# Placement of the first two projection units' output buffer, and the Pool engine's waits before that space is used again

A Trainium2 kernel in raw Bass, reviewed for correctness before it was run.

## The reference

~~~python
import math
import jax
import jax.numpy as jnp
from jax import lax
import numpy as np
D_MODEL = 2048
BATCH = 1
SEQ = 512
DEPTH = 1
DEC_BATCH = 8
DEC_SEQ = 1
PAST_LEN = 256
PAGE_SIZE = 128
HEAD_DIM = 128
N_HEADS = D_MODEL // 256
N_KV = N_HEADS // 4
GQA_R = N_HEADS // N_KV
D_NSA = N_HEADS * HEAD_DIM
D_GM = D_MODEL // 2
SGU_GROUPS = D_GM // 128
SGU_GW = D_GM // SGU_GROUPS
CHUNK = 128
CMP_LEN = 32
CMP_STRIDE = 16
SEL_LEN = 64
N_SEL = 16
WINDOW = 512
N_BUCKETS = 32
MAX_DIST = 128
D_FF = 4 * D_MODEL
QBLOCK = 128
EPS = 1e-6
NEG = -1e30
FORCE = 1e6
N_IN = 2 * D_GM + D_NSA + 3 * 2 * N_KV * HEAD_DIM + 3 * N_HEADS + 2 * D_MODEL
kernel_name = 'hybrid_gmlp_nsa_decode_step'
def rmsnorm(x, g):
    xf = x.astype(jnp.float32)
    y = xf * lax.rsqrt(jnp.mean(xf * xf, axis=-1, keepdims=True) + EPS)
    return y.astype(x.dtype) * g
def t5_bucket(rel):
    n = jnp.maximum(rel, 0)
    max_exact = N_BUCKETS // 2
    nf = jnp.maximum(n, 1).astype(jnp.float32)
    large = max_exact + (jnp.log(nf / max_exact) / math.log(MAX_DIST / max_exact)
                         * (N_BUCKETS - max_exact)).astype(jnp.int32)
    large = jnp.minimum(large, N_BUCKETS - 1)
    return jnp.where(n < max_exact, n, large)
def masked_softmax(s, mask):
    s = jnp.where(mask, s.astype(jnp.float32), NEG)
    p = jax.nn.softmax(s, axis=-1)
    return jnp.where(mask, p, 0.0)
def split_in(z):
    kvw = 2 * N_KV * HEAD_DIM
    sizes = (2 * D_GM, D_NSA, kvw, kvw, kvw, 3 * N_HEADS, D_MODEL, D_MODEL)
    cuts = [int(c) for c in np.cumsum(sizes)[:-1]]
    return jnp.split(z, cuts, axis=-1)
def project(x, g_mix_norm, w_in, g_sgu, g_q):
    B, T = x.shape[:2]
    z = rmsnorm(x, g_mix_norm) @ w_in
    uv, q, kvc, kvs, kvw, g_nsa, g_a, g_b = split_in(z)
    uv = jax.nn.gelu(uv)
    u = uv[..., :D_GM]
    v = rmsnorm(uv[..., D_GM:], g_sgu)
    q = rmsnorm(q.reshape(B, T, N_KV, GQA_R, HEAD_DIM), g_q) * (HEAD_DIM ** -0.5)
    rows = lambda a: a.reshape(B, T, 2, N_KV, HEAD_DIM)
    gates = jax.nn.sigmoid(g_nsa).reshape(B, T, N_KV, GQA_R, 3)
    return u, v, q, rows(kvc), rows(kvs), rows(kvw), gates, g_a, g_b
def spatial_gate(u, v, w_sgu, b_sgu):
    B, NCH, Tc = v.shape[:3]
    mask = jnp.tril(jnp.ones((Tc, Tc), dtype=bool))
    wm = jnp.where(mask, w_sgu[:, :Tc, :Tc], 0.0)
    vg = v.reshape(B, NCH, Tc, SGU_GROUPS, SGU_GW)
    s = jnp.einsum('gts,bnsgc->bntgc', wm, vg) + b_sgu[:, :Tc].T[:, :, None]
    return u * s.reshape(B, NCH, Tc, D_GM)
def compress(k, w, pos):
    B, L = k.shape[:2]
    r = CMP_LEN // CMP_STRIDE
    n = (L - CMP_LEN) // CMP_STRIDE + 1
    seg = k[:, :(n + r - 1) * CMP_STRIDE].reshape(B, n + r - 1, CMP_STRIDE, N_KV, HEAD_DIM)
    w_seg = w.reshape(r, CMP_STRIDE, HEAD_DIM, HEAD_DIM)
    p_seg = pos.reshape(r, CMP_STRIDE, 1, HEAD_DIM)
    out = jnp.einsum('bnsgd,sde->bnge', seg[:, 0:n] + p_seg[0], w_seg[0])
    for m in range(1, r):
        out = out + jnp.einsum('bnsgd,sde->bnge', seg[:, m:m + n] + p_seg[m], w_seg[m])
    return out
def nsa_keys(kvc, kvs, g_k, pos_cmp_k, w_cmp_k, pos_cmp_v, w_cmp_v):
    kc = rmsnorm(compress(kvc[:, :, 0], w_cmp_k, pos_cmp_k), g_k[0])
    vc = compress(kvc[:, :, 1], w_cmp_v, pos_cmp_v)
    c_end = jnp.arange(kc.shape[1]) * CMP_STRIDE + (CMP_LEN - 1)
    B, L = kvs.shape[:2]
    ns = -(-L // SEL_LEN)
    kvs = jnp.pad(kvs, ((0, 0), (0, ns * SEL_LEN - L), (0, 0), (0, 0), (0, 0)))
    to_blocks = lambda a: jnp.transpose(a.reshape(B, ns, SEL_LEN, N_KV, HEAD_DIM), (0, 3, 1, 2, 4))
    ks = to_blocks(rmsnorm(kvs[:, :, 0], g_k[1]))
    vs = to_blocks(kvs[:, :, 1])
    return kc, vc, c_end, ks, vs
def overlap(nc, ns):
    i = jnp.arange(nc)[:, None] * CMP_STRIDE
    j = jnp.arange(ns)[None, :] * SEL_LEN
    return ((i < j + SEL_LEN) & (i + CMP_LEN > j)).astype(jnp.float32)
def nsa_block(q, q_pos, gates, kc, vc, c_end, ks, vs, kw, vw, kw_pos, rel_bias):
    B, Tq = q.shape[:2]
    bt = rel_bias.reshape(N_BUCKETS, N_KV, GQA_R)
    rel_c = q_pos[:, None] - c_end[None, :]
    bias_c = jnp.transpose(bt[t5_bucket(rel_c)], (2, 3, 0, 1))
    s_c = jnp.einsum('btgrd,bcgd->bgrtc', q, kc) + bias_c
    p_c = masked_softmax(s_c, rel_c >= 0)
    o_c = jnp.einsum('bgrtc,bcgd->btgrd', p_c.astype(vc.dtype), vc)
    ns = ks.shape[2]
    n_pick = min(N_SEL, ns)
    imp = jnp.einsum('bgrtc,cj->bgtj', p_c, overlap(kc.shape[1], ns))
    blk = jnp.arange(ns)[None, :]
    cur = (q_pos // SEL_LEN)[:, None]
    forced = (blk == 0) | (blk == cur) | (blk == cur - 1)
    eligible = blk * SEL_LEN <= q_pos[:, None]
    imp = jnp.where(forced, FORCE, jnp.where(eligible, imp, -1.0))
    _, idx = lax.top_k(imp, n_pick)
    bi = jnp.arange(B)[:, None, None, None]
    gi = jnp.arange(N_KV)[None, :, None, None]
    k_sel = ks[bi, gi, idx]
    v_sel = vs[bi, gi, idx]
    k_pos = idx[..., None] * SEL_LEN + jnp.arange(SEL_LEN)
    rel_s = q_pos[None, None, :, None, None] - k_pos
    bias_s = jnp.moveaxis(jnp.transpose(bt, (1, 0, 2))[gi[..., None], t5_bucket(rel_s)], -1, 2)
    s_s = jnp.einsum('btgrd,bgtnsd->bgrtns', q, k_sel) + bias_s
    p_s = masked_softmax(s_s.reshape(B, N_KV, GQA_R, Tq, -1),
                         (rel_s >= 0).reshape(B, N_KV, 1, Tq, -1))
    o_s = jnp.einsum('bgrtk,bgtkd->btgrd', p_s.astype(vs.dtype),
                     v_sel.reshape(B, N_KV, Tq, -1, HEAD_DIM))
    rel_w = q_pos[:, None] - kw_pos[None, :]
    mask_w = (rel_w >= 0) & (rel_w < WINDOW) & (kw_pos[None, :] >= 0)
    bias_w = jnp.transpose(bt[t5_bucket(rel_w)], (2, 3, 0, 1))
    s_w = jnp.einsum('btgrd,bkgd->bgrtk', q, kw) + bias_w
    p_w = masked_softmax(s_w, mask_w)
    o_w = jnp.einsum('bgrtk,bkgd->btgrd', p_w.astype(vw.dtype), vw)
    return gates[..., 0:1] * o_c + gates[..., 1:2] * o_s + gates[..., 2:3] * o_w
def merge_ffn(x, o_a, o_b, g_a, g_b, w_proj_gmlp, w_proj_nsa, w_out, g_mlp_norm, w_up, w_down):
    mix = jax.nn.sigmoid(g_a) * (o_a @ w_proj_gmlp) + jax.nn.sigmoid(g_b) * (o_b @ w_proj_nsa)
    x = x + mix @ w_out
    hm = rmsnorm(x, g_mlp_norm)
    return x + jnp.square(jax.nn.relu(hm @ w_up)) @ w_down
def layer_prompt(x, rel_bias, g_mix_norm, w_in, g_sgu, w_sgu, b_sgu, g_q, g_k, pos_cmp_k, w_cmp_k,
                 pos_cmp_v, w_cmp_v, w_proj_gmlp, w_proj_nsa, w_out, g_mlp_norm, w_up, w_down):
    B, T = x.shape[:2]
    u, v, q, kvc, kvs, kvw, gates, g_a, g_b = project(x, g_mix_norm, w_in, g_sgu, g_q)
    n_ch = T // CHUNK
    o_a = spatial_gate(u.reshape(B, n_ch, CHUNK, D_GM), v.reshape(B, n_ch, CHUNK, D_GM),
                       w_sgu, b_sgu).reshape(B, T, D_GM)
    kc, vc, c_end, ks, vs = nsa_keys(kvc, kvs, g_k, pos_cmp_k, w_cmp_k, pos_cmp_v, w_cmp_v)
    pad = ((0, 0), (WINDOW, 0), (0, 0), (0, 0))
    kw = jnp.pad(rmsnorm(kvw[:, :, 0], g_k[2]), pad)
    vw = jnp.pad(kvw[:, :, 1], pad)
    def query_block(qb):
        t0 = qb * QBLOCK
        cut = lambda a, n: lax.dynamic_slice_in_dim(a, t0, n, axis=1)
        return nsa_block(cut(q, QBLOCK), t0 + jnp.arange(QBLOCK), cut(gates, QBLOCK), kc, vc, c_end,
                         ks, vs, cut(kw, WINDOW + QBLOCK), cut(vw, WINDOW + QBLOCK),
                         t0 - WINDOW + jnp.arange(WINDOW + QBLOCK), rel_bias)
    o_b = lax.map(query_block, jnp.arange(T // QBLOCK))
    o_b = jnp.moveaxis(o_b, 0, 1).reshape(B, T, D_NSA)
    y = merge_ffn(x, o_a, o_b, g_a, g_b, w_proj_gmlp, w_proj_nsa, w_out, g_mlp_norm, w_up, w_down)
    return y, kvc, kvs, kvw[:, T - min(WINDOW, T):], v[:, ((T - 1) // CHUNK) * CHUNK:]
def layer_sample(x, cache_c, cache_s, win_buf, page_table, rel_bias, g_mix_norm, w_in, g_sgu, w_sgu,
                 b_sgu, g_q, g_k, pos_cmp_k, w_cmp_k, pos_cmp_v, w_cmp_v, w_proj_gmlp, w_proj_nsa,
                 w_out, g_mlp_norm, w_up, w_down):
    B, T = x.shape[:2]
    u, v, q, kvc, kvs, kvw, gates, g_a, g_b = project(x, g_mix_norm, w_in, g_sgu, g_q)
    o_a = spatial_gate(u[:, None], v[:, None], w_sgu, b_sgu).reshape(B, T, D_GM)
    gather = lambda cache: cache[page_table].reshape(B, -1, 2, N_KV, HEAD_DIM)
    full_c = jnp.concatenate([gather(cache_c), kvc], axis=1)
    full_s = jnp.concatenate([gather(cache_s), kvs], axis=1)
    kc, vc, c_end, ks, vs = nsa_keys(full_c, full_s, g_k, pos_cmp_k, w_cmp_k, pos_cmp_v, w_cmp_v)
    nb = win_buf.shape[1]
    full_w = jnp.concatenate([win_buf, kvw], axis=1)
    kw = rmsnorm(full_w[:, :, 0], g_k[2])
    vw = full_w[:, :, 1]
    o_b = nsa_block(q, PAST_LEN + jnp.arange(T), gates, kc, vc, c_end, ks, vs, kw, vw,
                    PAST_LEN - nb + jnp.arange(nb + T), rel_bias).reshape(B, T, D_NSA)
    y = merge_ffn(x, o_a, o_b, g_a, g_b, w_proj_gmlp, w_proj_nsa, w_out, g_mlp_norm, w_up, w_down)
    return y, kvc, kvs, full_w[:, nb + T - min(WINDOW, PAST_LEN + T):], v
def setup_inputs(seed: int = 0) -> dict:
    key = jax.random.key(seed)
    ks = jax.random.split(key, 32)
    n_pages = PAST_LEN // PAGE_SIZE
    n_pool = (5 * DEC_BATCH * n_pages) // 4
    win_buf = min(WINDOW, PAST_LEN)
    nrm = lambda k, shape, scale: jax.random.normal(k, shape, jnp.float32) * scale
    gain = lambda k, shape: 1.0 + 0.02 * jax.random.normal(k, shape, jnp.float32)
    page_table = jax.random.permutation(ks[0], n_pool)[:DEC_BATCH * n_pages]
    page_table = page_table.reshape(DEC_BATCH, n_pages).astype(jnp.int32)
    return {
        'x_prompt': nrm(ks[1], (BATCH, SEQ, D_MODEL), 1.0),
        'x_sample': nrm(ks[2], (DEC_BATCH, DEC_SEQ, D_MODEL), 1.0),
        'cache_cmp_kv': nrm(ks[3], (DEPTH, n_pool, PAGE_SIZE, 2, N_KV, HEAD_DIM), 1.0),
        'cache_sel_kv': nrm(ks[4], (DEPTH, n_pool, PAGE_SIZE, 2, N_KV, HEAD_DIM), 1.0),
        'state_win_kv': nrm(ks[5], (DEPTH, DEC_BATCH, win_buf, 2, N_KV, HEAD_DIM), 1.0),
        'page_table': page_table,
        'rel_bias': nrm(ks[6], (N_BUCKETS, N_HEADS), 0.5),
        'g_mix_norm': gain(ks[7], (DEPTH, D_MODEL)),
        'w_in': nrm(ks[8], (DEPTH, D_MODEL, N_IN), D_MODEL ** -0.5),
        'g_sgu': gain(ks[9], (DEPTH, D_GM)),
        'w_sgu': nrm(ks[10], (DEPTH, SGU_GROUPS, CHUNK, CHUNK), 0.5 * CHUNK ** -0.5),
        'b_sgu': 1.0 + nrm(ks[11], (DEPTH, SGU_GROUPS, CHUNK), 0.1),
        'g_q': gain(ks[12], (DEPTH, HEAD_DIM)),
        'g_k': gain(ks[13], (DEPTH, 3, HEAD_DIM)),
        'pos_cmp_k': nrm(ks[14], (DEPTH, CMP_LEN, HEAD_DIM), 0.1),
        'w_cmp_k': nrm(ks[15], (DEPTH, CMP_LEN, HEAD_DIM, HEAD_DIM), (CMP_LEN * HEAD_DIM) ** -0.5),
        'pos_cmp_v': nrm(ks[16], (DEPTH, CMP_LEN, HEAD_DIM), 0.1),
        'w_cmp_v': nrm(ks[17], (DEPTH, CMP_LEN, HEAD_DIM, HEAD_DIM), (CMP_LEN * HEAD_DIM) ** -0.5),
        'w_proj_gmlp': nrm(ks[18], (DEPTH, D_GM, D_MODEL), D_GM ** -0.5),
        'w_proj_nsa': nrm(ks[19], (DEPTH, D_NSA, D_MODEL), D_NSA ** -0.5),
        'w_out': nrm(ks[20], (DEPTH, D_MODEL, D_MODEL), D_MODEL ** -0.5),
        'g_mlp_norm': gain(ks[21], (DEPTH, D_MODEL)),
        'w_up': nrm(ks[22], (DEPTH, D_MODEL, D_FF), D_MODEL ** -0.5),
        'w_down': nrm(ks[23], (DEPTH, D_FF, D_MODEL), D_FF ** -0.5),
    }
def reference(x_prompt, x_sample, cache_cmp_kv, cache_sel_kv, state_win_kv, page_table, rel_bias,
              g_mix_norm, w_in, g_sgu, w_sgu, b_sgu, g_q, g_k, pos_cmp_k, w_cmp_k, pos_cmp_v, w_cmp_v,
              w_proj_gmlp, w_proj_nsa, w_out, g_mlp_norm, w_up, w_down):
    x_p, x_s = x_prompt, x_sample
    outs = [[] for _ in range(8)]
    for l in range(DEPTH):
        lw = (g_mix_norm[l], w_in[l], g_sgu[l], w_sgu[l], b_sgu[l], g_q[l], g_k[l], pos_cmp_k[l],
              w_cmp_k[l], pos_cmp_v[l], w_cmp_v[l], w_proj_gmlp[l], w_proj_nsa[l], w_out[l],
              g_mlp_norm[l], w_up[l], w_down[l])
        x_p, pc, ps, pw, pv = layer_prompt(x_p, rel_bias, *lw)
        x_s, sc, ss, sw, sv = layer_sample(x_s, cache_cmp_kv[l], cache_sel_kv[l], state_win_kv[l],
                                           page_table, rel_bias, *lw)
        for lst, a in zip(outs, (pc, ps, pw, pv, sc, ss, sw, sv)):
            lst.append(a)
    p_cmp, p_sel, p_win, p_v, s_cmp, s_sel, s_win, s_v = [jnp.stack(a) for a in outs]
    return (x_p, x_s, p_cmp, p_sel, p_win, p_v, s_cmp, s_sel, s_win, s_v)
_drawn_inputs = setup_inputs
def setup_inputs(seed=0):
    import zlib
    import numpy as np
    out = dict(_drawn_inputs(seed))
    spreads = {}
    factors = {'g_mix_norm': 2.73,
     'g_sgu': 2.832,
     'g_q': 8.0,
     'g_k': 8.0,
     'pos_cmp_k': 8.0,
     'g_mlp_norm': 3.158}
    for name, (base, spread) in spreads.items():
        noise = np.random.default_rng([zlib.crc32(name.encode()), seed]).standard_normal(out[name].shape)
        drawn = base * np.exp(spread * noise) if base else spread * noise
        out[name] = jnp.asarray(drawn.astype(out[name].dtype))
    for name, factor in factors.items():
        out[name] = (out[name] * factor).astype(out[name].dtype)
    return out
~~~

## The kernel before

This version failed with a data race:

~~~text
RaceCondition: Single-core race (core 0)
WRITE(x_two_72) without proper synchronization with prior op WRITE(x_two_72) which is Activation instruction #36, but this WRITE is only synchronized with Activation instructions through #35.
Prior Instruction I-8824 : ACT Activation out=[dt.float32@x_two_72_set+4160:[[8320, 128], [1, 520]]] in=[dt.float32@x_raw_71_set+4160:[[8320, 128], [1, 520]], 0, 1, 0] func=ActivationFunctionType.Square  update:S[x_squared]++1
Current Instruction I-11297 : DVE TensorCopy wait:S[chunk_done]>=7 out=[dt.float32@x_two_72_set+4160:[[8320, 128], [1, 520]]] in=[dt.float32@mm_set:[[2048, 128], [512, 2], [1, 260]]]  update:S[first_read]++1
~~~

Parts that the change does not touch are left out, as marked.

~~~python
from contextlib import ExitStack, contextmanager
import numpy as np
import concourse.bass as bass
from concourse import mybir
F32 = mybir.dt.float32
F32R = mybir.dt.float32r
I32 = mybir.dt.int32
ALU = mybir.AluOpType
ACT = mybir.ActivationFunctionType
P = 128
D_MODEL, SEQ, DEC, PAST, PAGE = 2048, 512, 8, 256, 128
HD, NH, NKV, REP = 128, 8, 2, 4
D_GM, GRP, D_FF = 1024, 8, 8192
CMP_LEN, STRIDE = 32, 16
N_POOL = 20
EPS = 1e-6
NEG = -1e30
NB = 32
TOK = SEQ + DEC
HT = TOK // 2
KT = D_MODEL // P
CH = 4
CK = KT // CH
CW = CK * P
MB = D_MODEL // P
NCH = SEQ // P
NPG = PAST // PAGE
U_CMP, U_KV, U_Q, U_VU, U_GATE = 0, 4, 12, 20, 36
U_PROJ = U_GATE + 2 * MB
U_OUT = U_PROJ + MB
U_FF = U_OUT + MB
UNITS = U_FF
G_FF = 4 * P
NG = D_FF // G_FF
KP = KT // 2
BW = KP * P
NP = 7
A_HALF = NP * HT
B11, T4, B21, B22, T1, T3, T2 = range(NP)
TIMES = (B11, B21, T2, T1, T3, B22, T4)
FRESH = (True, True, False, True, False, False, False)
U0, D0, D1, U1, D2, D3 = range(6)
UPS = (U0, U1)
TILE_OF = {D0: 0, D1: 1, D2: 2, D3: 3}
COUNTS = ("e", "used", "copied", "c21", "read", "sums")
U_COUNTS = (NP, NP, 4, 1, 3, 4)
D_COUNTS = (4, 2 * NP, 8, 2, 3, 3)
FIRST_TOTAL = tuple(2 * u for u in U_COUNTS)
BODY_TOTAL = tuple(2 * u + 4 * d for u, d in zip(U_COUNTS, D_COUNTS))
RING_FIRST = (0, 1, 2) * 4 + (0, 1)
RING_BODY = (2, 0, 1, 2, 0, 1, 2, 0, 1, 2, 0, 1, 2, 0, 1, 2, 1, 0, 1, 2, 0, 1, 2, 0, 1, 2, 0, 2, 1, 0)
RING_LAST = (2, 0, 1, 2, 0, 2, 1, 0, 2, 1, 0, 2, 1, 2, 0, 1)
D_FREE = (4, 6, 14, 12)
D_ENTRY = (0, 0, 1, 2, 3, 3, 2)
D_SIDE = (0, 1, 0, 0, 0, 1, 1)
SLOTS = {U0: (0, 1, 3, 2), U1: (1, 0, 3, 2), D0: (1, 3), D1: (0, 2), D2: (0, 3), D3: (1, 2)}
SLOTS_LAST = {D0: (0, 3), D1: (1, 2), D2: (0, 3), D3: (1, 2)}
PHASE = {U0: 0, D0: 1, D1: 1, U1: 2, D2: 3, D3: 3}
# ... lines 59 to 118 left out
X_PIECES = ((0, 1), (1, 2), (2, CK), (CK, 6), (6, 2 * CK), (2 * CK, 3 * CK), (3 * CK, KT))
FIRST_W = {0: (0, 0, 1), 2: (2, 0, 1), 3: (0, 1, 2), 4: (2, 1, 2), 5: (1, 0, 2), 6: (3, 0, 2)}
L_ALL = SEQ + DEC * PAST
W_ALL = L_ALL // STRIDE
KVT_W = L_ALL + CMP_LEN
W_PROMPT = (SEQ - CMP_LEN) // STRIDE + 1
W_SAMPLE = (PAST - CMP_LEN) // STRIDE + 1
W_USED = W_ALL
CJ = 8
NREL = 640
N_GATE = 3 * NH
X_SEL, X_WIN = 32, 64
X_ROWS = X_WIN + 1
def seen(i):
    return (P * (i + 1) - CMP_LEN) // STRIDE + 1
class Steps:
    def __init__(self, eng, sem):
        self.eng, self.sem, self.n, self.local = eng, sem, 0, 0
    def did(self, ins):
        ins.then_inc(self.sem, 1)
        self.local += 1
        self.n = self.n + 1
        self.eng.wait_ge(self.sem, self.n)
    @contextmanager
    def loop(self, first, last, per):
        with self.eng.Fori(first, last) as i:
            before, start = self.local, self.n
            self.n = start + (i - first) * per
            yield i
            assert self.local - before == per, (self.local - before, per)
        self.local = before + per * (last - first)
        self.n = start + per * (last - first)
def build(nc, t):
    with ExitStack() as ctx:
        def sem(name):
            return ctx.enter_context(nc.semaphore(name))
        def dram(name, shape):
            return nc.dram_tensor(name, shape, F32).ap()
        base = nc.sbuf_base + (-nc.sbuf_base) % 64
        top = [base]
        def at(name, shape, offset, dt=F32):
            assert offset % 32 == 0, name
            size = 4 * int(np.prod(shape[1:]))
            assert offset + size <= nc.sbuf_usable_end, (name, offset + size - nc.sbuf_usable_end)
            return nc.alloc_sbuf_tensor_at(name, shape, dt, offset=offset)
        def new(name, shape, dt=F32):
            o = top[0]
            size = 4 * int(np.prod(shape[1:]))
            top[0] = o + size + (-size) % 32
            return at(name, shape, o, dt)
        w_raw = new("w_raw", [P, 4, 2 * CW])
        w_hi = new("w_hi", [P, CH, CW], F32R)
        w_lo = new("w_lo", [P, CH, CW], F32R)
        f0 = top[0]
        ones = new("ones", [P, P])
        gains = new("gains", [P, 48])
        small = new("small", [P, 192])
        f1 = top[0]
        ident = new("ident", [P, P])
        z = new("z", [P, 2, TOK])
        na = new("na", [P, TOK])
        nr = new("nr", [P, TOK])
        nq = new("nq", [P, TOK])
        rstd = new("rstd", [P, TOK])
        f2 = top[0]
        a_hi = new("a_hi", [P, KT, TOK], F32R)
        a_lo = new("a_lo", [P, KT, TOK], F32R)
        g_mix = gains[:, 0:16]
        g_mlp = gains[:, 16:32]
        g_sgu = gains[:, 32:40]
        g_q = gains[:, 40:41]
        g_k = gains[:, 41:44]
        g_qs = gains[:, 44:45]
        mx = small[:, 0:3]
        mn = small[:, 4:7]
        ls = small[:, 8:11]
        rl = small[:, 12:15]
        k_ss = small[:, 16:24]
        k_a = small[:, 24:32]
        k_r = small[:, 32:40]
        k_q = small[:, 40:48]
        k_rs = small[:, 48:56]
        minus_half = small[:, 56:64]
        w00 = small[:, 64:72]
        v_new = small[:, 80:112].rearrange("p (s b) -> p s b", s=4)
        gs_row = small[0:NH, 112:136].rearrange("p (b j) -> p b j", b=DEC)
        vs_tmp = small[:, 136:144]
        qm = small[:, 144:160].rearrange("p (g h) -> p g h", g=NKV)
        zone = top[0]
        q_t = new("q_t", [P, NH, TOK])
        k_t = new("k_t", [P, 4, TOK])
        v_row = new("v_row", [P, 4, NCH, HD])
        kc_t = new("kc_t", [P, NKV, W_USED])
        vc_t = new("vc_t", [P, NKV, W_USED])
        vc_p = new("vc_p", [P, NKV, HD])
        gates = new("gates", [P, NCH + 1, N_GATE])
        r1 = top[0]
        kv_t = new("kv_t", [P, 4, STRIDE, W_ALL + 2])
        r1_end = top[0]
        x_raw = at("x_raw", [P, KT, TOK], r1)
        x_two = at("x_two", [P, KT, TOK], zone)
        z_first = x_two[:, 2 * CH:2 * CH + 2, :]
        u_t = at("u_t", [P, GRP, TOK], r1)
        v_t = at("v_t", [P, GRP, TOK], r1 + 4 * GRP * TOK)
        r1b = r1 + 8 * GRP * TOK
        ks_t = at("ks_t", [P, NKV, PAST + 4], r1b)
        kw_t = at("kw_t", [P, NKV, PAST + 4], r1b + 2080)
        sp = at("sp", [NH, 3, PAST + 4], r1b + 4160)
        p_s = at("p_s", [P, SEQ], r1b)
        p_w = at("p_w", [P, SEQ], r1b + 2048)
        p_c = at("p_c", [P, 32], r1b + 4096)
        assert r1b + 8192 <= r1_end
        r2 = top[0]
        w_cmp = new("w_cmp", [P, 2, CJ, HD])
        pages = new("pages", [P, 2, NPG, 512])
        r2_end = top[0]
        stage = at("stage", [P, 4, 512], r2 + 8192)
        vx_s = at("vx_s", [X_ROWS, NKV, HD], r2)
        pt_s = at("pt_s", [P, 64], r2 + 3072)
        junk = at("junk", [P, 8, HD], r2 + 4096)
        wm = at("wm", [P, GRP, P], r2)
        b_bc = at("b_bc", [P, GRP, P], r2 + 4096)
        pt_sel = at("pt_sel", [P, NCH, P], r2 + 8192)
        pt_win = at("pt_win", [P, NCH, P], r2 + 10240)
        pt_cmp = at("pt_cmp", [P, P], r2 + 12288)
        r3 = top[0]
        sq = new("sq", [P, TOK])
        acc_v = new("acc_v", [P, TOK])
        wg_parts = at("wg_parts", [P, KT, 2 * N_GATE], r2 + 8192, F32R)
        wg_raw = at("wg_raw", [P, KT, N_GATE], r2 + 8192 + 3072)
        gz = at("gz", [P, NCH + 1, N_GATE], r2 + 8192 + 4608)
        g_t = at("g_t", [2 * N_GATE, TOK], r2 + 8192 + 5120)
        v_g = at("v_g", [P, TOK], r3)
        vr_g = new("vr_g", [P, NCH, P])
        toep = new("toep", [P, SEQ])
        q_h = new("q_h", [P, SEQ])
        oh = at("oh", [NB + 1, NREL], r2)
        rb = at("rb", [NB + 1, NH], r2 + 4 * NREL)
        rel_row = at("rel_row", [NH, NREL], r2 + 4 * NREL + 64)
        vx_t = new("vx_t", [P, NKV, X_ROWS])
        rel_s = new("rel_s", [NH, PAST + 4])
        table = new("table", [1, DEC * NPG], I32)
        g_in = at("g_in", [P, 2, 2, TOK], zone + 4 * NH * TOK)
        at_t = at("at_t", [P, KP, 2 * A_HALF], f2, F32R)
        x_home = at("x_home", [P, KP - 1, 2 * A_HALF], f2)
        o1 = f2 + 4 * (KP - 1) * 2 * A_HALF
        b_hi = at("b_hi", [P, KT, TOK], o1, F32R)
        b_lo = at("b_lo", [P, KT, TOK], o1 + 4 * KT * TOK, F32R)
        o2 = o1 + 8 * KT * TOK
        acc_x = at("acc_x", [P, TOK], o2)
        x2_14 = at("x2_14", [P, TOK], o2 + 4 * TOK)
        x2_15 = at("x2_15", [P, TOK], f2 - 8 * TOK - 32)
        x_sq = at("x_sq", [P, TOK], f2 - 4 * TOK - 32)
        ops = at("ops", [P, NP, HT], f1)
        hid = [at(f"hid{r}", [P, 4, HT], o1 + 4 * 2 * A_HALF + 16 * HT * r) for r in range(2)]
        t_sum = at("t_sum", [P, 3, HT], o1 + 8 * A_HALF + 32 * HT)
        o3 = o1 + 8 * A_HALF + 44 * HT + 16
        fb_mid = at("fb_mid", [P, 2, 2 * A_HALF], o3, F32R)
        o4 = o3 + 16 * A_HALF
        y_mid = at("y_mid", [P, 4, 4 * HT], o4)
        ops_15 = at("ops_15", [P, NP, HT], o3)
        nx = at("nx", [P, 4, TOK], o3 + 4 * A_HALF + 16)
        r_ff = at("r_ff", [P, TOK], f0)
        w_hi2 = at("w_hi2", [P, 2, CW], f0 + 4 * TOK, F32R)
        w_sum = at("w_sum", [P, BW], f0 + 4 * TOK + 4 * BW)
        w_lo2 = at("w_lo2", [P, 2, CW], f0 + 4 * TOK + 8 * BW, F32R)
        assert f0 + 4 * TOK + 8 * BW == f2 - 8 * TOK - 32
        w_lo_first = at("w_lo_first", [P, 2, CW], o3 + 4 * A_HALF + 16 + 16 * TOK, F32R)
        cell = at("cell", [P, 8], f2 - 32)
        fb_end = at("fb_end", [P, 2, 2 * A_HALF], f2, F32R)
        t_end = at("t_end", [P, 3, HT], f2 + 16 * A_HALF)
        y_end = at("y_end", [P, 4, 4 * HT], f2 + 16 * A_HALF + 12 * HT + 16)
        y_old = at("y_old", [P, 2, 2, 2, HT], f2 + 16 * A_HALF + 76 * HT + 16)
        ca, cb, cm = na, nr, nq
        mm = nc.alloc_psum_tensor("mm", [P, 4, 512], F32)
        aux = nc.alloc_psum_tensor("aux", [P, 4, 512], F32)
        rel_d = dram("rel_d", [NH, NREL])
        toep_d = dram("toep_d", [NH, P, SEQ])
        gate_d = dram("gate_d", [DEC, N_GATE])
        merge_d = dram("merge_d", [2 * MB, P, TOK])
        raw_loaded = [sem(f"raw_loaded{n}") for n in range(4)]
        hi_split = sem("hi_split")
        lo_split = sem("lo_split")
        chunk_done = sem("chunk_done")
        mm_read = sem("mm_read")
        a_ready = sem("a_ready")
        b_ready = sem("b_ready")
        act_hi = sem("act_hi")
        act_src = sem("act_src")
        x_loaded = [sem(f"x_loaded{n}") for n in range(len(X_PIECES))]
        first_loaded = [sem(f"first_loaded{u}") for u in range(2)]
        gains_loaded = sem("gains_loaded")
        consts_loaded = sem("consts_loaded")
        consts_set, ones_set = sem("consts_set"), sem("ones_set")
        cell_set = sem("cell_set")
        x_squared = sem("x_squared")
        x_added = sem("x_added")
        first_read = sem("first_read")
        squared = sem("squared")
        summed = sem("summed")
        norm_base = sem("norm_base")
        last_squared, x2_added = sem("last_squared"), sem("x2_added")
        norm_guess = sem("norm_guess")
        z_made = mm_read
        z_read = sem("z_read")
        z_stored = [sem(f"z_stored{n}") for n in range(2)]
        z_copied = sem("z_copied")
        pos_loaded = sem("pos_loaded")
        v_turned = sem("v_turned")
        v_row_made = sem("v_row_made")
        rel_made, rel_done = sem("rel_made"), sem("rel_done")
        rel_stored, toep_stored = sem("rel_stored"), sem("toep_stored")
        toep_loaded = sem("toep_loaded")
        table_loaded = sem("table_loaded")
        page_loaded = [sem(f"page_loaded{n}") for n in range(2)]
        page_turned = sem("page_turned")
        page_read = sem("page_read")
        cmp_loaded = [sem(f"cmp_loaded{n}") for n in range(2)]
        cmp_used = sem("cmp_used")
        kc_made, vc_made = sem("kc_made"), sem("vc_made")
        vcp_turned, vcp_made = sem("vcp_turned"), sem("vcp_made")
        wg_loaded, wg_hi_made, wg_split = sem("wg_loaded"), sem("wg_hi_made"), sem("wg_split")
        gates_summed, g_t_made, gates_turned, gz_made, gz_tanh, gates_made = (
            sem("gates_summed"), sem("g_t_made"), sem("gates_turned"), sem("gz_made"), sem("gz_tanh"),
# ... lines 343 to 435 left out
        GATE_OF = (1, 2, 0)
        CONSTS = 16 * 3
# ... lines 438 to 522 left out
        def _(pe):
            def unit(u, ah, al, ready, need, hooks=(), before=None, projections=False,
                     first_hook=None, among=None):
                n = num(u)
                if first_hook:
                    first_hook()
                for c in range(CH):
                    pe.wait_ge(lo_split, 4 * n + c + 1)
                    pe.wait_ge(ready, need(c))
# ... lines 532 to 541 left out
                    first = c % 2 == 0 if projections else c == 0
                    final = c % 2 == 1 if projections else c == CH - 1
                    for k in range(CK):
                        kt = CK * c + k
# ... lines 546 to 592 left out
            def x_sum():
                pe.wait_ge(x_added, 1)
                for h in range(2):
                    last = pe.matmul(aux[:, h, 0:HT], ones[:, :], x_two[:, 0, h * HT:(h + 1) * HT],
                                     start=True, stop=True)
                last.then_inc(summed, 1)
            def first_units():
# ... lines 600 to 602 left out
                pe.wait_ge(consts_set, 1)
                for n in range(2 * CH):
                    c, u = n // 2, n % 2
                    pe.wait_ge(lo_split, n + 1)
                    for k in range(CK):
                        kt = CK * c + k
                        if u == 0:
                            pe.wait_ge(a_ready, kt + 1)
                        wh, wl = w_hi[:, n % CH, k * P:(k + 1) * P], w_lo[:, n % CH, k * P:(k + 1) * P]
                        for w, a, part in ((wh, a_hi, 0), (wh, a_lo, 1), (wl, a_hi, 2)):
                            for h in range(2):
# ... lines 614 to 625 left out
            def compress(n):
                def go():
                    kv, part = divmod(n, CMP_LEN // CJ)
                    if n == 0:
                        pe.wait_ge(page_read, NPG * DEC)
                        pe.wait_ge(z_copied, U_KV)
                        pe.wait_ge(pos_loaded, 64)
                        pe.wait_ge(g_t_made, 1)
# ... lines 634 to 728 left out
            PER = NPG + 3
# ... lines 730 to 947 left out
        def _(act):
# ... lines 949 to 957 left out
            def beside(u, jobs=(), first=None):
                if first:
                    first()
                for c in range(CH):
                    hi(after(u), c)
                    if c < len(jobs) and jobs[c]:
# ... lines 964 to 973 left out
            def first_hi(n):
# ... lines 975 to 977 left out
                else:
                    act.wait_ge(raw_loaded[2 * u + c // 2], 16)
                if n >= CH:
                    act.wait_ge(chunk_done, n - CH + 1)
                run(w_hi[:, n % CH, :], raw((0, u), c), ACT.Copy).then_inc(hi_split, 1)
            def x_hi(kt):
                for n, (k0, k1) in enumerate(X_PIECES):
# ... lines 985 to 993 left out
            def x_square(kt):
                run(x_two[:, kt, :], x_raw[:, kt, :], ACT.Square).then_inc(x_squared, 1)
            for c, (k0, k1) in enumerate(((0, 2), (2, 5), (5, 8), (8, 8))):
                x_chunk(c)
                for kt in range(k0, k1):
                    x_square(kt)
            def store(n):
                act.wait_ge(z_made, n + 1)
                act.dma_start(t["kv_t"][n], z_first[:, n, :] if n < 2 else z[:, n % 2, :]).then_inc(z_stored[n % 2], 16)
            def square(n, u, src):
                act.wait_ge(z_made, num(u) + 1)
# ... lines 1005 to 1017 left out
            def rows_out(n):
                act.wait_ge(z_made, n + 1)
                src = z_first[:, n, 0:SEQ] if n < 2 else z[:, n % 2, 0:SEQ]
                run(kv_t[:, n, :, 0:SEQ // STRIDE], src.rearrange("p (w j) -> p j w", j=STRIDE), ACT.Copy
                    ).then_inc(z_copied, 1)
            beside(straight(3), [lambda: rows_out(0), lambda: (store(2), rows_out(1)), lambda: rows_out(2)])
            store(3)
# ... lines 1025 to 1097 left out
            def mixed(kt):
                act.wait_ge(chunk_done, CH * (U_PROJ - 1) + kt // CK + 1)
                src = u_t[:, kt, :] if kt < GRP else q_t[:, kt - GRP, :]
                run(a_hi[:, kt, :], src, ACT.Copy).then_inc(act_hi, 1)
# ... lines 1102 to 1152 left out
            start = Part(0, U0)
            ff_hi_in(start, 0, (chunk_done, CH * (UNITS - 1) + 2))
            ff_hi_in(start, 1, (at_ready, KP - 1))
            act.wait_ge(mm_read, U_OUT + 2 * MB - 1)
            act.wait_ge(chunk_done, CH * UNITS)
            run(ops_15[:, 0:2, :], halves(x2_14[:, :]), ACT.Copy, scale=g_mlp[:, 2 * KP - 2:2 * KP - 1]
                ).then_inc(at_src, 1)
            act.wait_ge(at_src, 5 * KP - 3)
            run(at_t[:, KP - 1, 0:4 * HT].rearrange("p (a b) -> p a b", b=HT)[:, 0:4:2, :], ops_15[:, 0:4:2, :], ACT.Copy
                ).then_inc(at_hi, 1)
            ff_hi_in(start, 2, (chunk_done, CH * UNITS))
            act.wait_ge(mm_read, U_OUT + 2 * MB)
            run(nx[:, 1, :], x2_15[:, :], ACT.Square).then_inc(last_squared, 1)
# ... lines 1166 to 1292 left out
            for p in range(2):
                act.wait_ge(z_stored[p], 16 * (U_Q // 2))
        @block.vector
        def _(dve):
# ... lines 1297 to 1302 left out
            def beside(u, jobs=(), first=None):
                if first:
                    first()
                for c in range(CH):
                    lo(after(u), c)
                    if c < len(jobs) and jobs[c]:
# ... lines 1309 to 1318 left out
            def scale_out(u, dst):
                dve.wait_ge(chunk_done, CH * num(u) + CH)
                dve.tensor_tensor(halves(dst), pair(u[1]), halves(rstd[:, :]), ALU.mult).then_inc(mm_read, 1)
            def rel_rows():
# ... lines 1323 to 1329 left out
            def first_lo(n):
                dve.wait_ge(hi_split, n + 1)
                dve.tensor_tensor(w_lo[:, n % CH, :], raw((0, n % 2), n // 2), w_hi[:, n % CH, :].bitcast(F32),
                                  ALU.subtract).then_inc(lo_split, 1)
            def x_lo(kt):
                dve.wait_ge(act_hi, kt + 1)
                dve.scalar_tensor_tensor(a_lo[:, kt, :], x_raw[:, kt, :], g_mix[:, kt:kt + 1],
                                         a_hi[:, kt, :].bitcast(F32), ALU.mult, ALU.subtract).then_inc(a_ready, 1)
            for c in range(CH):
                x_lo(CK * c)
                first_lo(2 * c)
# ... lines 1341 to 1343 left out
            def x_sum(k, d, far):
                dve.wait_ge(x_squared, min(k + far + d, KT))
                return dve.tensor_tensor(x_two[:, k:k + d, :], x_two[:, k:k + d, :],
                                         x_two[:, k + far:k + far + d, :], ALU.add)
            def first_copy(u):
                dve.wait_ge(chunk_done, 2 * CH - 1 + u)
                dve.tensor_copy(halves(z_first[:, u, :]), pair(u)).then_inc(first_read, 1)
            def first_scale(u):
                dve.wait_ge(first_read, u + 1)
                dve.tensor_tensor(z_first[:, u, :], z_first[:, u, :], rstd[:, :], ALU.mult).then_inc(mm_read, 1)
            def z_free(n):
                if 4 <= n < U_Q + 2:
                    dve.wait_ge(z_stored[n % 2], 16 * min(n // 2, U_Q // 2))
                if 4 <= n < U_KV + 2:
                    dve.wait_ge(z_copied, n - 1)
                if n > U_KV + 1 and n % 2 == 1:
                    dve.wait_ge(v_row_made, min((n - U_KV) // 2, 4))
# ... lines 1361 to 1611 left out
            def head(h, extra=()):
                for i in range(NCH):
                    a = NCH * h + i
                    u = (U_GATE // 2 + 2 * h + i // 2, i % 2)
                    more_jobs = extra[i] if i < len(extra) else [None] * CH
                    jobs = [[lambda: divide(h, a, i)], [lambda: group(h, i)] if i >= 2 else [],
                            [lambda: probs_out(a, i)], []]
                    for c in range(CH):
                        if more_jobs[c]:
                            jobs[c].append(more_jobs[c])
# ... lines 1622 to 1634 left out
            with steps.loop(REP, NH - 1, 16) as h:
                head(h)
            head(NH - 1, [[None] * CH] * 3 + [[lambda: mixed(0, CK), None, None, lambda: (dve.wait_ge(u_mixed, NH), mixed(CK, GRP))]])
            dve.wait_ge(aux3_read, 6 * NH)
            mixed(GRP, KT)
            with dve.Fori(0, MB // 2) as i:
                for p in range(2):
# ... lines 1642 to 1648 left out
                    beside(u, [None, first])
                    dve.wait_ge(chunk_done, CH * n + CH)
                    dve.tensor_tensor(halves(cb[:, :]), pair(1), halves(g_in[:, p, 1, :]), ALU.mult).then_inc(mm_read, 1)
                    dve.wait_ge(mm_read, 2 * n - U_PROJ + 2)
# ... lines 1653 to 1679 left out
            def x2_sum(i, p):
                u = (U_OUT // 2 + i, p)
                dve.wait_ge(x_in_loaded[p], 16 * i + 16)
                dve.wait_ge(chunk_done, CH * num(u) + CH)
                dve.tensor_tensor(halves(x2_of(i, p)), pair(p), halves(x2_of(i, p)), ALU.add).then_inc(mm_read, 1)
            for p in range(2):
# ... lines 1686 to 1869 left out
                else:
                    for n in range(2):
                        down_sum(to, n)
                    ff_lo_in(to, 0)
                c_in(p, 1)
                c_in(p, 2)
            def down_part(p):
                to, last = p.following(), whole(p.g, NG)
                late = p.n == (D2 if last else D1)
                turn = p.n in (D0, D2) and not last
                r = 0 if p.n == D0 else 1
                if late:
                    down_sum(p, 2)
                ff_lo_in(p, 1)
                if not late:
                    down_sum(p, 2)
                ff_lo_in(p, 2)
                if whole(p.g, NG - 1) and p.n == D3:
                    hidden_sums(NG - 1, 1)
                if last and p.n == D3:
                    old_in(p, 0)
                if not late:
                    cs_in(p, 0)
                ff_lo_in(p, 3)
                if late:
                    cs_in(p, 0)
                if turn:
                    hidden(p.g, r, 0)
                if to and not to.up:
                    for n in range(2):
                        down_sum(to, n)
                    ff_lo_in(to, 0)
                if turn:
                    hidden(p.g, r, 1)
                if to and to.up:
                    ff_lo_in(to, 0)
                    up_sum(to, 0)
                if whole(p.g, NG - 1) and p.n == D3:
                    for n in range(2):
                        hidden_lo(NG - 1, 0, n)
                if last and p.n == D3:
                    for n in (1, 2):
                        old_in(p, n)
                cs_in(p, 1)
                cs_in(p, 2)
                if last and p.n == D3:
                    for m in range(2):
                        old_in(p, 3 + m)
                if whole(p.g, NG - 1) and p.n == D3:
                    for n in range(2):
                        hidden_lo(NG - 1, 1, n)
            def body(g):
                for n in parts_of(g):
                    if n in UPS:
                        up_part(Part(g, n))
                    else:
                        down_part(Part(g, n))
            body(0)
            body(1)
            with dve.Fori(2, NG - 1) as g:
                body(g)
            body(NG - 1)
            body(NG)
        @block.gpsimd
        def _(pool):
            steps = Steps(pool, pool_step)
            pool.memset(ones[:, :], 1.0).then_inc(ones_set, 1)
            pool.memset(small[:, 173:174], 0.0).then_inc(cell_set, 1)
            pool.wait_ge(cell_set, 1)
            pool.dma_start(oh[:, :], t["one_hot"]).then_inc(consts_loaded, 16)
            pool.dma_start(rb[0:NB, :], t["rel_bias"]).then_inc(consts_loaded, 16)
            pool.dma_start(w00, t["w_00"].to_broadcast([P, GRP])).then_inc(consts_loaded, 16)
            pool.dma_start(table[:, :], t["table"]).then_inc(table_loaded, 16)
            steps.did(pool.memset(rb[NB:NB + 1, :], NEG))
            steps.did(pool.memset(ident[:, :], 0.0))
            pool.affine_select(out=ident[:, :], in_=ident[:, :], compare_op=ALU.not_equal, fill=1.0, base=0,
                               pattern=[[-1, P]], channel_multiplier=1).then_inc(consts_set, 1)
            pool.wait_ge(consts_set, 1)
            steps.did(pool.memset(minus_half, -0.5))
            steps.did(pool.memset(vx_t[:, :, :], 0.0))
            steps.did(pool.memset(vc_p[:, :, :], 0.0))
            pool.memset(qm[:, :, :], 0.0).then_inc(consts_set, 1)
            def load_w_cmp(n):
                pool.dma_start(w_cmp[:, n % 2, :, :], t["w_cmp"][n]).then_inc(cmp_loaded[n % 2], 16)
            def load_pages(h, p):
                for k in range(NPG):
                    page = pool.value_load(table[0:1, bass.ds(NPG * h + k, 1)], min_val=0, max_val=N_POOL - 1)
                    pool.dma_start(pages[:, p, k, :], t["cache_cmp"][page]).then_inc(page_loaded[p], 16)
            pool.wait_ge(table_loaded, 16)
            pool.wait_ge(a_ready, KT)
            load_pages(0, 0)
            load_pages(1, 1)
            pool.wait_ge(summed, 1)
            for s in range(4):
                pool.dma_start(kv_t[:, s, :, W_ALL:W_ALL + 2], t["pos"][s // NKV]).then_inc(pos_loaded, 16)
            pool.wait_ge(z_copied, 1)
            steps.did(pool.memset(acc_v[:, :], 0.0))
            pool.wait_ge(rel_done, 1)
            pool.dma_start(rel_d, rel_row[:, :]).then_inc(rel_stored, 16)
            pool.wait_ge(rel_stored, 16)
            pool.dma_start(toep_d, bass.AP(tensor=rel_d.tensor, offset=P - 1,
                                           ap=[[NREL, NH], [-1, P], [1, SEQ]])).then_inc(toep_stored, 16)
            load_w_cmp(0)
            load_w_cmp(1)
            with pool.Fori(1, DEC // 2) as i:
                for p in range(2):
                    pool.wait_ge(page_turned, 2 * (2 * i + p - 2) + 2)
                    load_pages(2 * i + p, p)
            pool.wait_ge(page_turned, NPG * DEC)
            pool.dma_start(wg_raw[:, :, :], t["w_gates"]).then_inc(wg_loaded, 16)
            def load_keys(b):
                load_stage(b, 0, keys_loaded)
            def load_values(b):
                load_stage(b, 1, values_loaded)
            def load_stage(b, kv, loaded):
                cut = slice(kv * NKV * HD, (kv + 1) * NKV * HD)
                for k in range(NPG):
                    page = pool.value_load(table[0:1, bass.ds(NPG * b + k, 1)], min_val=0, max_val=N_POOL - 1)
                    pool.dma_start(stage[:, k, cut], t["cache_sel"][page][:, cut]).then_inc(loaded, 16)
                pool.dma_start(stage[:, 2:4, cut], t["state"][b].rearrange("(c p) n -> p c n", c=2)[:, :, cut]
                               ).then_inc(loaded, 16)
            for n in range(2, 2 * CMP_LEN // CJ):
                pool.wait_ge(cmp_used, n - 1)
                load_w_cmp(n)
                if n == 2 * CMP_LEN // CJ - 2:
                    pool.wait_ge(gates_made, 1)
                    pool.dma_start(gate_d, gates[P - DEC:P, NCH, :]).then_inc(gate_stored, 16)
                    pool.wait_ge(gate_stored, 16)
                    pool.dma_start(gs_row, gate_d.rearrange("b (h j) -> h b j", h=NH)).then_inc(gate_loaded, 16)
                    load_keys(0)
            def smp_pair(b, ahead):
                pool.wait_ge(smp_base, b + 1)
                pool.tensor_tensor(k_r, k_a, minus_half, ALU.pow).then_inc(smp_guess, 1)
                pool.wait_ge(smp_out, b)
                load_values(b)
                if ahead:
                    pool.wait_ge(smp_kturned, 2 * b + 2)
                    load_keys(b + 1)
                pool.wait_ge(z_read, 2 * b + 1)
                pool.wait_ge(v_acc, b)
                steps.did(pool.tensor_tensor(sq[:, :], v_t[:, b, :], v_t[:, b, :], ALU.mult))
                pool.tensor_tensor(acc_v[:, :], acc_v[:, :], sq[:, :], ALU.add).then_inc(v_acc, 1)
            with steps.loop(0, DEC - 1, 1) as b:
                smp_pair(b, True)
            smp_pair(DEC - 1, False)
            pool.wait_ge(smp_read, DEC)
            pool.memset(pt_cmp[:, :], 0.0).then_inc(pads_set, 1)
            pool.dma_start(wm[:, :, :], t["w_mix"]).then_inc(gm_loaded, 16)
            pool.dma_start(b_bc[:, :, :].rearrange("p g t -> p (g t)"), t["b_mix"].to_broadcast([P, GRP * P])
                           ).then_inc(gm_loaded, 16)
            pool.wait_ge(gm_loaded, 32)
            pool.affine_select(out=wm[:, :, :], in_=wm[:, :, :], compare_op=ALU.is_ge, fill=0.0, base=0,
                               pattern=[[0, GRP], [1, P]], channel_multiplier=-1).then_inc(w_masked, 1)
            pool.wait_ge(v_normed, 1)
            pool.dma_start(t["v_t"], v_t[:, :, SEQ - P:TOK]).then_inc(v_stored, 16)
            with steps.loop(0, MB, 2) as m:
                for p in range(2):
                    pool.wait_ge(g_tanh, 2 * m + p + 1)
                    carry(nc.gpsimd)
                    steps.did(pool.tensor_scalar(z[:, p, :], z[:, p, :], 0.5, 0.5, ALU.mult, ALU.add))
                    pool.dma_start(merge_d[2 * m + p], z[:, p, :]).then_inc(g_stored[p], 16)
            pool.wait_ge(aux3_read, 6 * NH)
            pool.wait_ge(v_stored, 16)
            for p in range(2):
                pool.wait_ge(g_stored[p], 16 * MB)
            with pool.Fori(0, MB // 2) as i:
                for p in range(2):
                    pool.wait_ge(mm_read, U_PROJ + 2 * (2 * i + p) - 2)
                    pool.dma_start(g_in[:, p, :, :], merge_d.rearrange("(m t) p n -> m p t n", t=2)[2 * i + p]
                                   ).then_inc(g_loaded[p], 16)
            pool.wait_ge(mm_read, U_OUT + MB)
            pool.wait_ge(b_ready, MB)
            steps.did(pool.memset(acc_x[:, :], 0.0))
            def x_in(i, p):
                pool.dma_start(x2_of(i, p), t["x_t"][2 * i + p]).then_inc(x_in_loaded[p], 16)
            def x2_spill(i, p):
                m = 2 * i + p
                pool.wait_ge(mm_read, U_OUT + MB + m + 1)
                if not (type(i) is int and i == 0):
                    pool.wait_ge(x2_stored[p], 16 * i)
                pool.dma_start(t["y_t"][m], x2_of(i, p)).then_inc(x2_stored[p], 16)
                if not (type(i) is int and i == MB // 2 - 1):
                    x_in(i + 1, p)
                if type(m) is int and m == MB - 1:
                    return
                if not (type(m) is int and m == 0):
                    pool.wait_ge(x2_squared, m)
                carry(nc.gpsimd)
                steps.did(pool.tensor_tensor(x_sq[:, :], x2_of(i, p), x2_of(i, p), ALU.mult))
                pool.tensor_tensor(acc_x[:, :], acc_x[:, :], x_sq[:, :], ALU.add).then_inc(x2_squared, 1)
            for p in range(2):
# ... lines 2061 to 2105 left out
_INS = ["x_t", "w", "w_ff", "gains", "one_hot", "rel_bias", "w_00", "table", "w_cmp", "pos", "cache_cmp", "cache_sel",
        "state", "w_gates", "w_mix", "b_mix"]
_OUTS = [("y_t", (MB, P, TOK)), ("kv_t", (U_Q, P, TOK)), ("v_t", (P, GRP, P + DEC)), ("win", (DEC, PAST, 512))]
# ... lines 2109 to 2158 left out
def kernel(**inputs):
# ... lines 2160 to 2163 left out
    t = {n: nc.dram_tensor(f"in_{n}", arrays[n].shape, mybir.dt.from_np(arrays[n].dtype), kind="ExternalInput").ap()
         for n in _INS}
    t |= {n: nc.dram_tensor(f"out_{n}", shape, F32, kind="ExternalOutput").ap() for n, shape in _OUTS}
# ... lines 2167 to 2180 left out
~~~

## The change

The staging buffer `z_first`, which holds the first two projection outputs, moves out of the `x_two` squares into space that is idle early in the kernel: `acc_v`, `vr_g` and the start of `toep`. `first_copy` can then drain PSUM while ScalarE is still squaring the input. Before Pool clears `acc_v` and lets the bias table be built, it waits until both row copies and both output stores have read `z_first`.

~~~diff
--- before.py
+++ after.py
@@ -216,9 +216,8 @@
         kv_t = new("kv_t", [P, 4, STRIDE, W_ALL + 2])
         r1_end = top[0]
         x_raw = at("x_raw", [P, KT, TOK], r1)
         x_two = at("x_two", [P, KT, TOK], zone)
-        z_first = x_two[:, 2 * CH:2 * CH + 2, :]
         u_t = at("u_t", [P, GRP, TOK], r1)
         v_t = at("v_t", [P, GRP, TOK], r1 + 4 * GRP * TOK)
         r1b = r1 + 8 * GRP * TOK
         ks_t = at("ks_t", [P, NKV, PAST + 4], r1b)
@@ -243,8 +242,9 @@
         pt_cmp = at("pt_cmp", [P, P], r2 + 12288)
         r3 = top[0]
         sq = new("sq", [P, TOK])
         acc_v = new("acc_v", [P, TOK])
+        z_first = at("z_first", [P, 2, TOK], r3 + 4 * TOK)
         wg_parts = at("wg_parts", [P, KT, 2 * N_GATE], r2 + 8192, F32R)
         wg_raw = at("wg_raw", [P, KT, N_GATE], r2 + 8192 + 3072)
         gz = at("gz", [P, NCH + 1, N_GATE], r2 + 8192 + 4608)
         g_t = at("g_t", [2 * N_GATE, TOK], r2 + 8192 + 5120)
@@ -1961,9 +1961,11 @@
             load_pages(1, 1)
             pool.wait_ge(summed, 1)
             for s in range(4):
                 pool.dma_start(kv_t[:, s, :, W_ALL:W_ALL + 2], t["pos"][s // NKV]).then_inc(pos_loaded, 16)
-            pool.wait_ge(z_copied, 1)
+            pool.wait_ge(z_copied, 2)
+            for n in range(2):
+                pool.wait_ge(z_stored[n], 16)
             steps.did(pool.memset(acc_v[:, :], 0.0))
             pool.wait_ge(rel_done, 1)
             pool.dma_start(rel_d, rel_row[:, :]).then_inc(rel_stored, 16)
             pool.wait_ge(rel_stored, 16)
~~~

## The check

The check is the build for the chip, then a run in the instruction-level simulator with its race detector on. The run must end, and the outputs must be finite and agree with the reference within bounds. The ways it can end:

A. it passes
B. a data race: two accesses to the same memory (SBUF, PSUM or DRAM) that nothing orders, a PSUM bank conflict among them
C. a semaphore race: a wait that different increments can meet, or an increment or clear that is not ordered with a wait and can change what the wait sees
D. deadlock or hang: instructions wait on each other for ever, whether the build finds the cycle, the simulator stops, or the run times out
E. NaN or inf turns up in an output or on the way
F. wrong values: finite, but they differ from the reference by more than the check allows
G. a read of memory that was never written or still holds another tile's data, or an access out of bounds
H. the build refuses the kernel: no space, an operand or instruction that the hardware rules do not allow, or a check of the builder such as low-precision accumulation
I. the chip stops the program with an error

## The review, before the run

**The old race.** `first_copy(0)` wrote row 8 of `x_two` (element 4160 = 8·520) while ACT's Square of that row was not ordered with it. `z_first` no longer lies in `x_two`, so that pair is gone. The squares also survive until the `x_sum` tree adds them.

**The new placement.** `z_first` is 2·520·4 = 4160 bytes at `r3 + 2080`.
- Plane 0 lies exactly on `acc_v` (r3+2080 to 4160).
- Plane 1 covers r3+4160 to 6240. That is `vr_g` (to 6208) plus the first 32 bytes of `toep`.
- It misses `sq`, `q_h`, `vx_t` and `table`. The early Pool memset of `vx_t` (from r3+10304) and the `table` load do not touch it.
- The offset 2080 = 65·32 meets the assert in `at`, and the space limit is unaffected.

**Writers and readers of `z_first`.**
- DVE writes it in `first_copy` after `chunk_done` 7 and 8, the last chunks of units 0 and 1.
- `first_scale` waits for `first_read`.
- ACT's `store` and `rows_out` wait for `z_made`.

These are safe.

**Next users of the bytes.**
- `acc_v` is cleared by Pool. `z_copied` ≥ 2 covers both `rows_out` reads, since ACT increments it in order.
- The `toep` load must follow `toep_stored`, which Pool issues after its new waits.
- The `vr_g` writer is not shown, but it is used late. If it is DVE, `z_free(4)` and `z_free(5)` already wait for 32 on each `z_stored`.

**The store semaphores deserve the least trust.** `store(n)` increments `z_stored[n % 2]` by 16, so `store(0)` and `store(2)` share `z_stored[0]`.
- `z_free` waits only for `4 <= n`. Nothing shown makes `store(2)` wait for `store(0)`: it reads `z[:, 0, :]`, and ACT waits only for `z_made` ≥ 3.
- Pool now does `pool.wait_ge(z_copied, 2)` and then `pool.wait_ge(z_stored[n], 16)`.
- The second `z_copied` increment comes from the job `(store(2), rows_out(1))`. When Pool reaches the wait for 16, ACT has therefore already issued `store(2)`.
- If `store(0)` was issued earlier, as its number suggests, two DMAs of 16 are then on one semaphore. The value 16 can be reached by either one, or by a mix of both.

The Trainium skill's DMA: Bandwidth & Descriptors page says that completion is not FIFO per issuing engine, and that two DMAs in flight on one semaphore can satisfy a wait meant for the first. So 16 does not prove that `store(0)` has read plane 0 before `memset(acc_v)`.

The older wait in `z_free(4)` is for 32, the sum of both stores, and has no such ambiguity. The seven `x_loaded` semaphores and the paired `page_loaded` and `cmp_loaded` follow the same discipline. `z_stored[1]` has the same weakness with `store(3)`, but there the second store need not have been issued yet.

A wait for 32 on `z_stored[0]` would be exact, because `store(4)` follows `z_free(4)`, which itself needs 32. Separate semaphores for the first two stores would also do.

In time, `store(0)` probably ends before `store(2)` starts. A checker that takes one queue's DMAs as ordered would pass this. One that does not would report the wait, or else the `acc_v` write against the store's read.

**Deadlock.** Pool is now held until chunk 1 of the ACT pass beside unit 3, instead of chunk 0. Pages for samples 0 and 1 and the `pos` loads are issued earlier. Pages from sample 2 on already had to wait for `rel_done`. A cycle would need PE to require sample 2 by chunk 1 of unit 3, and the hidden hooks leave a small doubt.

**Other aliases.** `kv_t` over `x_raw` is guarded by `a_ready` = KT and `summed`. `vc_p` starts 35712 bytes into the zone, past the end of `x_two` at 33280.

**Numerics.** The arithmetic is unchanged, and `z_first` is fully written before it is read.

Chances: A 29%, B 15%, C 42%, D 4%, E 1%, F 4%, G 2%, H 2%, I 1%.

Forecast: C

## The result

The version failed with a semaphore race.

~~~text
SemaphoreRace: Pool (I-14419) waits for semaphore $136 z_stored0 >= 16, which can be met by Activation (I-8857) (incremented it to 16) and also by Activation (I-8868) (incremented it to 32): on hardware the wait may pass after either.
~~~

## The repair

A later version passed the same check. Against the failing version:

~~~diff
--- before.py
+++ after.py
@@ -1956,22 +1956,18 @@
                     page = pool.value_load(table[0:1, bass.ds(NPG * h + k, 1)], min_val=0, max_val=N_POOL - 1)
                     pool.dma_start(pages[:, p, k, :], t["cache_cmp"][page]).then_inc(page_loaded[p], 16)
             pool.wait_ge(table_loaded, 16)
             pool.wait_ge(a_ready, KT)
             load_pages(0, 0)
             load_pages(1, 1)
             pool.wait_ge(summed, 1)
             for s in range(4):
                 pool.dma_start(kv_t[:, s, :, W_ALL:W_ALL + 2], t["pos"][s // NKV]).then_inc(pos_loaded, 16)
-            pool.wait_ge(z_copied, 2)
-            for n in range(2):
-                pool.wait_ge(z_stored[n], 16)
-            steps.did(pool.memset(acc_v[:, :], 0.0))
             pool.wait_ge(rel_done, 1)
             pool.dma_start(rel_d, rel_row[:, :]).then_inc(rel_stored, 16)
             pool.wait_ge(rel_stored, 16)
             pool.dma_start(toep_d, bass.AP(tensor=rel_d.tensor, offset=P - 1,
                                            ap=[[NREL, NH], [-1, P], [1, SEQ]])).then_inc(toep_stored, 16)
             load_w_cmp(0)
             load_w_cmp(1)
             with pool.Fori(1, DEC // 2) as i:
                 for p in range(2):
@@ -2005,18 +2001,22 @@
                 pool.wait_ge(smp_out, b)
                 load_values(b)
                 if ahead:
                     pool.wait_ge(smp_kturned, 2 * b + 2)
                     load_keys(b + 1)
                 pool.wait_ge(z_read, 2 * b + 1)
                 pool.wait_ge(v_acc, b)
                 steps.did(pool.tensor_tensor(sq[:, :], v_t[:, b, :], v_t[:, b, :], ALU.mult))
                 pool.tensor_tensor(acc_v[:, :], acc_v[:, :], sq[:, :], ALU.add).then_inc(v_acc, 1)
+            pool.wait_ge(z_copied, U_KV)
+            for n in range(2):
+                pool.wait_ge(z_stored[n], 16 * (U_Q // 2))
+            steps.did(pool.memset(acc_v[:, :], 0.0))
             with steps.loop(0, DEC - 1, 1) as b:
                 smp_pair(b, True)
             smp_pair(DEC - 1, False)
             pool.wait_ge(smp_read, DEC)
             pool.memset(pt_cmp[:, :], 0.0).then_inc(pads_set, 1)
             pool.dma_start(wm[:, :, :], t["w_mix"]).then_inc(gm_loaded, 16)
             pool.dma_start(b_bc[:, :, :].rearrange("p g t -> p (g t)"), t["b_mix"].to_broadcast([P, GRP * P])
                            ).then_inc(gm_loaded, 16)
             pool.wait_ge(gm_loaded, 32)
~~~

## Which parts matter

Each of these was run through the same check:

- only the part of the repair at lines 1965 to 1968 (from `pool.wait_ge(z_copied, 2)`) of the failing version: read memory that it had not written, or went out of bounds ("RuntimeError: Attempt to read data for sbuf tensor acc_v_93 (id: 50) accessed memory that's potentially conflicting with /   - z_first_94 (line 163, ")
- only the part of the repair at lines 2014 to 2014 (from `with steps.loop(0, DEC - 1, 1) as b:`) of the failing version: failed with a semaphore race, as before

## Why

**The fault.** The lines are the two that Pool gained before clearing `acc_v`: `for n in range(2):` and `pool.wait_ge(z_stored[n], 16)`. The count 16 is meant to say that the store out of plane `n` of `z_first` has finished. It does not say that, because `store` reuses the semaphore: `.then_inc(z_stored[n % 2], 16)`. Stores 0, 2, 4 and on all add 16 to `z_stored[0]`.

**Order of events, by code order.**
- `store(2)` sits in the job `(store(2), rows_out(1))`. ACT issues it before the `rows_out(1)` that raises `z_copied` to 2.
- Pool first waits `pool.wait_ge(z_copied, 2)`. When it reaches the wait on `z_stored[0]`, `store(2)` has therefore been issued.
- Inside `store(2)` ACT waits only for `z_made`, and `store(2)` reads `z[:, 0, :]`, a different buffer. `z_free` starts its `z_stored` waits at `4 <= n`. No printed line makes `store(2)` wait for `store(0)` to finish.

Two DMAs of 16 may thus be in flight on one semaphore while Pool waits for 16. Either can meet it. The tool says this of `z_stored0 >= 16`: I-8857 took it to 16, I-8868 to 32. From the code these are the first two even stores; the message does not name them. The wait then fails to protect plane 0, which lies on the same bytes as `acc_v` (r3 + 2080), from the memset.

**What the repair does.** It has two parts.
- The four lines from `pool.wait_ge(z_copied, 2)` to the memset are removed. This takes the ambiguous wait away.
- The memset returns just before `with steps.loop(0, DEC - 1, 1) as b:`, the first printed use of `acc_v`, behind `pool.wait_ge(z_stored[n], 16 * (U_Q // 2))`. With `U_Q` = 12 there are six stores per parity, so the wait is for 96. That is the final total, which only all six stores together can reach. ACT's own closing wait uses the same value.

**What the part runs show.** With only the removal, the semaphore race is no longer what is reported. Nothing clears `acc_v`, though, and the check stops on a read of `acc_v_93` whose bytes still belong to `z_first_94`. With only the added block, the old wait is still there and the race returns as before. Both parts are needed: the first removes the racing wait, and the second supplies the zeroing behind a wait that proves its point. This is a cure and not a silencing, since the new wait covers every store that reads `z_first`.

The change from `z_copied` 2 to `U_KV` has no part in the reported race. ACT's copies come in order, and 2 already covered both row copies out of `z_first`.

**Not settled.**
- `z_stored[1]` had the same weakness through `store(3)`. Whether the tool would have reported it next is not run.
- Waiting for 32 on both semaphores at the old place looks unambiguous, because `z_free(4)` and `z_free(5)` need 32 before the next store of each parity can follow. Not run.
- Waiting for 96 at the old place would hold back Pool's later page loads. Whether that hangs is not run.
- The removed waits also stood ahead of the `toep` chain, and `toep` shares 32 bytes with plane 1. The repaired version passed, so the check found that order sound, but the line that gives it is not printed.

## On a chip

It could do harm. The Trainium skill's DMA: Bandwidth & Descriptors page says that engines post their increments one by one and that two DMAs in flight on one semaphore can satisfy a wait meant for the first, so the memset could zero part of plane 0 while `store(0)` still reads it and spoil the output `t["kv_t"][0]`. That needs `store(0)` to be still unfinished after `store(2)` has been issued, which the code allows but which looks unlikely in time; no chip run is shown.

## The review in hindsight

The review was right in letter and cause. The deciding step was to look at who else increments the semaphore: "`store(n)` increments `z_stored[n % 2]` by 16, so `store(0)` and `store(2)` share `z_stored[0]`." It then used the position of `store(2)` ahead of `rows_out(1)` to show that Pool's preceding wait for `z_copied` ≥ 2 guarantees the second store has been issued. Its sentence "The value 16 can be reached by either one, or by a mix of both" is close to the tool's message.

It also contrasted the wait with the one for 32 in `z_free(4)`, which is a sum and not ambiguous. The repair follows the same idea with the full total of 96. What it left open was whether the checker would treat two DMAs of one issuing engine as ordered, and it kept 29% on a pass. The run shows that, for this wait on their shared semaphore, it does not.

## What to carry to other kernels

When a new wait is placed on an existing DMA semaphore, list every DMA that increments it and find which of them can be in flight before the wait passes. A wait for a partial count is sound only if the later increments are ordered after that count is reached; otherwise wait for the total, after checking that no transfer in it depends on the waiter, or give each transfer in flight its own semaphore. Being issued from one engine does not order the increments of two DMAs on one semaphore. When a wait moves later, move the initialisation it guards with it, because removing the waits and the clear here without putting the clear back turned the race into a read of another buffer's bytes.
